# A change to a kernel

A Trainium2 kernel in Tile. Each change is traced through the code before it is run; then its result is given, and at the end why.

## The reference

~~~python
import jax, jax.numpy as jnp
from jax import lax
import numpy as np
D_MODEL = 1024
BATCH = 1
SEQ = 256
DEPTH = 2
MIX_WIDTH = D_MODEL
SGU_CHUNK = 128
SGU_WIDTH = MIX_WIDTH // 2
SGU_GROUPS = 4
SGU_GROUP_DIM = SGU_WIDTH // SGU_GROUPS
ATT_WIDTH = MIX_WIDTH - SGU_WIDTH
ATT_HEAD_DIM = 64
ATT_HEADS = ATT_WIDTH // ATT_HEAD_DIM
IDX_HEADS = 4
IDX_HEAD_DIM = 64
TOPK_MAX = 256
ROPE_THETA = 500000.0
ROPE_FRACTION = 4
D_FF = 2816
Q_BLOCK = 128
RMS_EPS = 1e-6
N_MOD = 9
OFF_SGU_U = 0
OFF_SGU_V = OFF_SGU_U + SGU_WIDTH
OFF_Q = OFF_SGU_V + SGU_WIDTH
OFF_K = OFF_Q + ATT_WIDTH
OFF_V = OFF_K + ATT_WIDTH
OFF_IQ = OFF_V + ATT_WIDTH
OFF_IK = OFF_IQ + IDX_HEADS * IDX_HEAD_DIM
OFF_IW = OFF_IK + IDX_HEAD_DIM
PROJ_WIDTH = OFF_IW + IDX_HEADS
kernel_name = "hymba_gmlp_dsa_macaron_adaln"
def rms_norm(x, g):
    xf = x.astype(jnp.float32)
    y = xf * lax.rsqrt(jnp.mean(xf * xf, axis=-1, keepdims=True) + RMS_EPS)
    return (y * g.astype(jnp.float32)).astype(x.dtype)
def modulate(h, shift, scale):
    return h * (1 + scale[:, None, :]) + shift[:, None, :]
def swiglu(h, w_in, w_out):
    g, u = jnp.split(h @ w_in, 2, axis=-1)
    return (jax.nn.silu(g) * u) @ w_out
def rope_tables(positions, rot_dim):
    inv_freq = ROPE_THETA ** (-jnp.arange(0, rot_dim, 2, dtype=jnp.float32) / rot_dim)
    ang = positions.astype(jnp.float32)[..., None] * inv_freq
    return jnp.cos(ang)[:, :, None, :], jnp.sin(ang)[:, :, None, :]
def partial_rope(x, cos, sin):
    half = cos.shape[-1]
    rot = 2 * half
    xr = x[..., :rot].astype(jnp.float32)
    x1, x2 = xr[..., :half], xr[..., half:]
    out = jnp.concatenate([x1 * cos - x2 * sin, x2 * cos + x1 * sin], axis=-1).astype(x.dtype)
    return jnp.concatenate([out, x[..., rot:]], axis=-1)
def chunked_sgu(u, v, w_s, b_s):
    B, S, _ = u.shape
    n_chunk = S // SGU_CHUNK
    v = v.reshape(B, n_chunk, SGU_CHUNK, SGU_GROUPS, SGU_GROUP_DIM)
    causal = jnp.tril(jnp.ones((SGU_CHUNK, SGU_CHUNK), dtype=bool))
    w = jnp.where(causal[None], w_s, 0).astype(v.dtype)
    mixed = jnp.einsum('gts,bnsgc->bntgc', w, v) + b_s.T[None, None, :, :, None].astype(v.dtype)
    return u * mixed.reshape(B, S, SGU_WIDTH)
def dsa_attention(q, k, v, qi, ki, wi):
    B, S = q.shape[0], q.shape[1]
    top_k = min(TOPK_MAX, S // 4)
    n_blk = S // Q_BLOCK
    def to_blocks(a):
        return a.reshape((B, n_blk, Q_BLOCK) + a.shape[2:]).swapaxes(0, 1)
    t_blocks = jnp.arange(S, dtype=jnp.int32).reshape(n_blk, Q_BLOCK)
    key_pos = jnp.arange(S, dtype=jnp.int32)
    ki_f = ki.astype(jnp.float32)
    scale = ATT_HEAD_DIM ** -0.5
    def one_block(args):
        qb, qib, wib, tb = args
        logits = jax.nn.relu(jnp.einsum('bqhd,bsd->bqhs', qib.astype(jnp.float32), ki_f))
        score = jnp.einsum('bqh,bqhs->bqs', wib.astype(jnp.float32), logits)
        causal = key_pos[None, :] <= tb[:, None]
        score = jnp.where(causal[None], score, -jnp.inf)
        _, idx = lax.top_k(score, top_k)
        valid = idx <= tb[None, :, None]
        kg = jax.vmap(lambda kb, ib: kb[ib])(k, idx)
        vg = jax.vmap(lambda vb, ib: vb[ib])(v, idx)
        s = jnp.einsum('bqhd,bqkhd->bhqk', qb, kg).astype(jnp.float32) * scale
        s = jnp.where(valid[:, None], s, -jnp.inf)
        p = jax.nn.softmax(s, axis=-1).astype(vg.dtype)
        return jnp.einsum('bhqk,bqkhd->bqhd', p, vg)
    out = lax.map(one_block, (to_blocks(q), to_blocks(qi), to_blocks(wi), t_blocks))
    return out.swapaxes(0, 1).reshape(B, S, ATT_WIDTH)
def token_mix(h, cos, sin, w_in, sgu_w, sgu_b, w_out):
    B, S, _ = h.shape
    p = h @ w_in
    u = jax.nn.gelu(p[..., OFF_SGU_U:OFF_SGU_V], approximate=False)
    va = jax.nn.gelu(p[..., OFF_SGU_V:OFF_Q], approximate=False)
    a_out = chunked_sgu(u, va, sgu_w, sgu_b)
    q = partial_rope(p[..., OFF_Q:OFF_K].reshape(B, S, ATT_HEADS, ATT_HEAD_DIM), cos, sin)
    k = partial_rope(p[..., OFF_K:OFF_V].reshape(B, S, ATT_HEADS, ATT_HEAD_DIM), cos, sin)
    v = p[..., OFF_V:OFF_IQ].reshape(B, S, ATT_HEADS, ATT_HEAD_DIM)
    qi = partial_rope(p[..., OFF_IQ:OFF_IK].reshape(B, S, IDX_HEADS, IDX_HEAD_DIM), cos, sin)
    ki = partial_rope(p[..., OFF_IK:OFF_IW][:, :, None, :], cos, sin)[:, :, 0, :]
    wi = p[..., OFF_IW:PROJ_WIDTH]
    b_out = dsa_attention(q, k, v, qi, ki, wi)
    return jnp.concatenate([a_out, b_out], axis=-1) @ w_out
def setup_inputs(seed: int = 0) -> dict:
    key = jax.random.key(seed)
    ks = jax.random.split(key, 24)
    f32 = jnp.float32
    L, D = DEPTH, D_MODEL
    def nrm(k, shape, scale):
        return jax.random.normal(k, shape, f32) * scale
    x = jax.random.normal(ks[0], (BATCH, SEQ, D), f32)
    c = jax.random.normal(ks[1], (BATCH, D), f32)
    positions = (jnp.arange(SEQ, dtype=jnp.int32)[None, :]
                 + jax.random.randint(ks[2], (BATCH, 1), 0, 4096, dtype=jnp.int32))
    return {
        "x": x,
        "c": c,
        "positions": positions,
        "ada_w": nrm(ks[3], (L, D, N_MOD * D), 0.5 * D ** -0.5),
        "ada_b": nrm(ks[4], (L, N_MOD * D), 0.01),
        "norm_ffn1": 1.0 + nrm(ks[5], (L, D), 0.02),
        "ffn1_w_in": nrm(ks[6], (L, D, 2 * D_FF), D ** -0.5),
        "ffn1_w_out": nrm(ks[7], (L, D_FF, D), D_FF ** -0.5),
        "norm_mix": 1.0 + nrm(ks[8], (L, D), 0.02),
        "mix_w_in": nrm(ks[9], (L, D, PROJ_WIDTH), D ** -0.5),
        "sgu_w": nrm(ks[10], (L, SGU_GROUPS, SGU_CHUNK, SGU_CHUNK), SGU_CHUNK ** -0.5),
        "sgu_b": 1.0 + nrm(ks[11], (L, SGU_GROUPS, SGU_CHUNK), 0.02),
        "mix_w_out": nrm(ks[12], (L, MIX_WIDTH, D), MIX_WIDTH ** -0.5),
        "norm_ffn2": 1.0 + nrm(ks[13], (L, D), 0.02),
        "ffn2_w_in": nrm(ks[14], (L, D, 2 * D_FF), D ** -0.5),
        "ffn2_w_out": nrm(ks[15], (L, D_FF, D), D_FF ** -0.5),
        "final_norm": 1.0 + nrm(ks[16], (D,), 0.02),
    }
def reference(x, c, positions, ada_w, ada_b, norm_ffn1, ffn1_w_in, ffn1_w_out,
              norm_mix, mix_w_in, sgu_w, sgu_b, mix_w_out,
              norm_ffn2, ffn2_w_in, ffn2_w_out, final_norm):
    cos, sin = rope_tables(positions, ATT_HEAD_DIM // ROPE_FRACTION)
    cos, sin = cos.astype(x.dtype), sin.astype(x.dtype)
    c_act = jax.nn.silu(c)
    for l in range(DEPTH):
        mod = c_act @ ada_w[l] + ada_b[l]
        sh1, sc1, g1, sh2, sc2, g2, sh3, sc3, g3 = jnp.split(mod, N_MOD, axis=-1)
        h = modulate(rms_norm(x, norm_ffn1[l]), sh1, sc1)
        x = x + 0.5 * g1[:, None, :] * swiglu(h, ffn1_w_in[l], ffn1_w_out[l])
        h = modulate(rms_norm(x, norm_mix[l]), sh2, sc2)
        x = x + g2[:, None, :] * token_mix(h, cos, sin, mix_w_in[l], sgu_w[l], sgu_b[l], mix_w_out[l])
        h = modulate(rms_norm(x, norm_ffn2[l]), sh3, sc3)
        x = x + 0.5 * g3[:, None, :] * swiglu(h, ffn2_w_in[l], ffn2_w_out[l])
    return rms_norm(x, final_norm)
_drawn_inputs = setup_inputs
def setup_inputs(seed=0):
    import zlib
    import numpy as np
    out = dict(_drawn_inputs(seed))
    spreads = {}
    factors = {'ada_b': 3.614,
     'norm_ffn1': 8.0,
     'norm_mix': 5.031,
     'sgu_b': 8.0,
     'norm_ffn2': 8.0,
     'final_norm': 2.866}
    for name, (base, spread) in spreads.items():
        noise = np.random.default_rng([zlib.crc32(name.encode()), seed]).standard_normal(out[name].shape)
        drawn = base * np.exp(spread * noise) if base else spread * noise
        out[name] = __import__('jax').numpy.asarray(drawn.astype(out[name].dtype))
    for name, factor in factors.items():
        out[name] = (out[name] * factor).astype(out[name].dtype)
    return out
~~~

## The kernel

This version passes the check below. Parts that the changes do not touch are left out, as marked.

~~~python
import math
from contextlib import ExitStack
import concourse.bass as bass
import concourse.tile as tile
from concourse import mybir
from concourse.masks import make_identity
from concourse._compat import with_exitstack
F32 = mybir.dt.float32
F32R = mybir.dt.float32r
I32 = mybir.dt.int32
AF = mybir.ActivationFunctionType
ALU = mybir.AluOpType
AX = mybir.AxisListType
P = 128
D = 1024
KD = D // P
DFF = 2816
KF = DFF // P
DEPTH = 2
EPS = 1e-6
NB = 11
LAG = 6
NRAW = 5
HOLD = 3
TAIL = 4
VX = 188
ADA_D = 4
D_EVP = 0
D_V = 0
D_V2 = 0
D_K = 0
D_Q = 0
D_SC = 12
TPA = 0
EV_D = 1
TR_D = 3
MA0 = 8
MA1 = 30
NG = 4
GW = D // NG
PEJ = 4
RED_ACT = 1
SCOL = 3
SPUMP = 0
FA0 = 20
FA1 = 66
NSRAW = 8
NV = 2
GAP = 0
# ... lines 50 to 54 left out
F0 = 14
F1 = 62
ADA0_ACT = 0
XN_ACT = 0
COL_D = 2
YH = 1
TRL = 5
XPOS = 2
WLEAD = 0
U_IT = 7
U_KT = 10
U_QT = 14
U_S = 16
U_PT = 21
U_PV = 25
U_SG = 18
U_SO = 21
U_TA = 23
U_EA = 23
U_V = 24
U_SC = 20
U_PE = 21
U_VA = 16
TKS = 2
U_KE = 9
U_QE = 12
PQ = 1
TOPK = 64
NEG = -3.0e38
TAKEN = -3.2e38
BIG = 1.0e30
INV_FREQ = [1.0, 0.1939227432012558, 0.03760603070259094, 0.007292664609849453,
# ... lines 87 to 89 left out
PI_IN = 3.1415925
@with_exitstack
def trunk(ctx, tc, x_in, c_in, pos_in, ada_w, ada_b, norm_ffn1, ffn1_w_in, ffn1_w_out,
# ... lines 93 to 95 left out
    V, S, G, T = nc.vector, nc.scalar, nc.gpsimd, nc.tensor
    ctx.enter_context(tc.manual_schedule())
    const = ctx.enter_context(tc.tile_pool(name="const", bufs=1))
    small = ctx.enter_context(tc.tile_pool(name="small", bufs=2))
    rawp = ctx.enter_context(tc.tile_pool(name="rawp", bufs=NRAW))
    hlp = ctx.enter_context(tc.tile_pool(name="hlp", bufs=NB))
    aap = ctx.enter_context(tc.tile_pool(name="aap", bufs=2))
    vecp = ctx.enter_context(tc.tile_pool(name="vecp", bufs=NV))
    accp = ctx.enter_context(tc.tile_pool(name="accp", bufs=6, space=bass.MemoryType.PSUM))
    tpp = ctx.enter_context(tc.tile_pool(name="tpp", bufs=2, space=bass.MemoryType.PSUM))
    def bcast_row(ap_row, n):
        return bass.AP(tensor=ap_row.tensor, offset=ap_row.offset, ap=[[0, P], [1, n]])
    ident = const.tile([P, P], F32, name="ident")
    make_identity(nc, ident)
    c_raw = const.tile([P, KD], F32, name="c_raw")
    nc.sync.dma_start(c_raw, c_in.rearrange("o (p j) -> (o p) j", p=P))
    ccol = const.tile([P, KD], F32, name="ccol")
    S.activation(ccol, c_raw, AF.Silu)
    negm = const.tile([P, 2 * P], F32, name="negm")
    V.memset(negm, 1.0)
    ones = const.tile([P, P], F32R, name="ones")
    V.tensor_copy(ones, negm[:, :P])
    mhalf = const.tile([P, 1], F32, name="mhalf")
    G.memset(mhalf, -0.5)
    def causal_mask():
        G.memset(negm, 0.0)
        G.affine_select(out=negm, in_=negm, pattern=[[-1, 2 * P]], compare_op=ALU.is_ge, fill=NEG,
                        base=P, channel_multiplier=1)
    posi = const.tile([P, 2], I32, name="posi")
    sbT = const.tile([P, DEPTH, 4], F32, name="sbT")
    cosT = const.tile([P, 2, 16], F32, name="cosT")
    sinT = const.tile([P, 2, 16], F32, name="sinT")
    def load_small():
        for b in range(2):
            G.dma_start(posi[:, b:b + 1], pos_in[:, b * P:(b + 1) * P].rearrange("o p -> p o"))
        for l in range(DEPTH):
            G.dma_start(sbT[:, l, :], sgu_b[l].rearrange("g t -> t g"))
    def rope_tables():
        posf = small.tile([P, 2], F32, name="posf", tag="posf")
        V.tensor_copy(posf, posi)
        yield
        invt = small.tile([P, 8], F32, name="invt", tag="invt")
# ... lines 138 to 140 left out
        ang = const.tile([P, 2, 8], F32, name="ang")
# ... lines 142 to 144 left out
        nf = const.tile([P, 2, 8], F32, name="nf")
        ni = const.tile([P, 2, 8], I32, name="ni")
        t2 = const.tile([P, 2, 8], F32, name="t2")
# ... lines 148 to 157 left out
        V.tensor_scalar(nf, ang, math.pi, None, op0=ALU.is_gt)
# ... lines 159 to 161 left out
        V.tensor_tensor(nf, nf, t2, op=ALU.subtract)
# ... lines 163 to 180 left out
    x = [const.tile([P, D], F32, name=f"x{b}") for b in range(2)]
    xm = [const.tile([P, D], F32, name=f"xm{b}") for b in range(2)]
    cols = const.tile([P, DEPTH, 96], F32, name="cols")
    ab = const.tile([P, DEPTH, 3, 2, KD], F32, name="ab")
# ... lines 185 to 188 left out
    def add_w(src, kt, cols):
        seq.append(dict(k="w", src=src, kt=kt, cols=cols))
        n_w[0] += 1
    def add_ada(l, v, kind, scale, gn):
        return [dict(k="a", l=l, v=v, j=j, kind=kind, scale=scale, gn=gn) for j in range(KD)]
    def ffn_units(w_in, w_out):
# ... lines 195 to 208 left out
    MIX_CHUNKS = [("idx", 2560 - VX, 324 + VX), ("k", 1536, 512), ("q", 1024, 512), ("va", 512, 512),
                  ("u", 0, 512), ("v", 2048, 512 - VX)]
    def mix_units(w_in, w_out):
        u = []
        for _, c0, w in MIX_CHUNKS:
            for k0 in range(0, KD, 2):
                u.append(dict(k="w", kt=2, cols=w,
                              src=w_in[k0 * P:(k0 + 2) * P, c0:c0 + w].rearrange(
                                  "(k p) c -> p k c", p=P)))
        for k in range(KD):
            u.append(dict(k="w", kt=1, cols=D, src=w_out[k * P:(k + 1) * P, :].rearrange(
                "(k p) c -> p k c", p=P)))
        return u
    def weave(us, ads, lo, hi):
        res, n = [], len(ads)
        tot = max(n // KD * (KD + GAP), 1)
        pos = [lo + (hi - lo) * (i // KD * (KD + GAP) + i % KD + GAP // 2) // tot for i in range(n)]
        ai = 0
        for i, e in enumerate(us):
            while ai < n and pos[ai] <= i:
                res.append(ads[ai])
                ai += 1
            res.append(e)
        res += ads[ai:]
        return res
    def vecs(l, names):
        r = []
        for nm in names:
            kind, i = nm[0], int(nm[1])
            gn = (norm_ffn1, norm_mix, norm_ffn2)[i - 1]
            v = (i - 1) * 3 + {"B": 0, "A": 1, "G": 2}[kind]
            r += add_ada(l, v, kind, 1.0 if i == 2 else 0.5, gn[l])
        return r
    phases = []
# ... lines 243 to 247 left out
        u3, _ = ffn_units(ffn2_w_in[l], ffn2_w_out[l])
# ... lines 249 to 267 left out
    hold = [0]
    W = []
# ... lines 270 to 273 left out
    vec = {}
    pend = []
    def defer(n, fn):
        pend.append([n, fn])
    def item_done():
        run = []
        for p_ in pend:
            p_[0] -= 1
        run = [p_ for p_ in pend if p_[0] <= 0]
        for p_ in run:
            pend.remove(p_)
        for p_ in run:
            p_[1]()
    def flush():
        while pend:
            pend.pop(0)[1]()
    def dma_fill():
        while dp[0] < len(seq):
# ... lines 292 to 300 left out
            if e["k"] == "s":
                t = startp[0].tile([P, D], F32, name="sraw", tag="sraw")
            else:
                t = rawp.tile([P, D], F32, name="raw", tag="raw")
# ... lines 305 to 320 left out
            else:
                l, v, j = e["l"], e["v"], e["j"]
                if j == KD - 1 and e["kind"] == "G":
                    e["vec"] = vecp.tile([P, D], F32, name="vec", tag="vec")
# ... lines 325 to 328 left out
    def ada_finish(e, hi, lo, slot):
        def run():
            t = e["vec"]
            for h in range(2):
                sl = slice(h * 512, h * 512 + 512)
                ps = tp_tile()
                T.matmul(ps, ones, hi[:, sl], start=True, stop=False)
                T.matmul(ps, ones, lo[:, sl], start=False, stop=True)
                V.tensor_tensor(t[:, sl], ps, t[:, sl], op=ALU.add)
            vec[(e["l"], e["kind"], e["v"] // 3 + 1)] = t
            ring[slot] = True
        return run
    have = set()
    def col_bias(l, i, kind, cs, k0):
        n = cs.shape[-1]
        v = (i - 1) * 3 + (kind == "A")
        bias = cols[:, l, v * KD + k0:v * KD + k0 + n]
        have.add((l, i, kind))
        if kind == "A":
            gn = cols[:, l, 72 + (i - 1) * KD + k0:72 + (i - 1) * KD + k0 + n]
            dst = ab[:, l, i - 1, 0, k0:k0 + n]
            V.scalar_tensor_tensor(dst, cs, 1.0, bias, op0=ALU.add, op1=ALU.add)
            V.tensor_tensor(dst, dst, gn, op=ALU.mult)
        else:
            V.tensor_tensor(ab[:, l, i - 1, 1, k0:k0 + n], cs, bias, op=ALU.add)
    def col_finish(e, acc):
        def run():
            cs = small.tile([P, KD], F32, name="cs", tag="cs")
            def half(h):
                ps = transposes(lambda i: acc[:, (h * 4 + i) * P:(h * 4 + i + 1) * P], 4)
                def red():
                    V.tensor_reduce(cs[:, h * 4:h * 4 + 4], ps.rearrange("p (k t) -> p k t", k=4),
                                    axis=AX.X, op=ALU.add)
                    if h == 1:
                        col_bias(e["l"], e["v"] // 3 + 1, e["kind"], cs, 0)
                evac_later(EV_D, red)
            half(0)
            defer(COL_D, lambda: half(1))
        return run
    def pump(quota=2, force=False):
        dma_fill()
        if hold[0] > 0 and not force:
            return
        while sp[0] < len(seq) and quota > 0:
            e = seq[sp[0]]
            if e["k"] == "s":
# ... lines 375 to 377 left out
                continue
            need = e["k"] == "w" or (e["kind"] == "G" and e["j"] == KD - 1)
            r = len(ring)
            if need and r >= NB and not ring[r - NB]:
                assert not force, (r, ring[r - NB:], wcur, [q[0] for q in pend])
                break
            if e["k"] == "a":
                j = e["j"]
                if j == 0:
                    aacc = accs[0] = aap.tile([P, D], F32, name="aacc", tag="aacc")
                    if ADA0_ACT:
                        S.activation(aacc, e["raw"], AF.Copy, scale=ccol[:, 0:1])
                    else:
                        V.tensor_scalar(aacc, e["raw"], ccol[:, 0:1], None, op0=ALU.mult)
                else:
                    aacc = accs[0]
                    V.scalar_tensor_tensor(aacc, e["raw"], ccol[:, j:j + 1], aacc,
                                           op0=ALU.mult, op1=ALU.add)
                if j == KD - 1 and e["kind"] != "G":
                    defer(ADA_D, col_finish(e, aacc))
            if need:
                ring.append(False)
                hi = hlp.tile([P, D], F32R, name="whi", tag="whi")
                lo = hlp.tile([P, D], F32R, name="wlo", tag="wlo")
                if e["k"] == "w":
                    n = e["kt"] * e["cols"]
                    src = e["raw"][:, :n]
                    quota -= 1
                else:
                    n = D
                    src = aacc
                S.activation(hi[:, :n], src, AF.Copy)
                V.tensor_tensor(lo[:, :n], src, hi[:, :n].bitcast(F32), op=ALU.subtract)
                if e["k"] == "w":
                    e["hi"], e["lo"], e["slot"] = hi, lo, r
                    W.append(e)
                else:
                    defer(ADA_D, ada_finish(e, hi, lo, r))
            sp[0] += 1
# ... lines 417 to 419 left out
    def next_w(b):
        while wcur[b] >= len(W):
            pump(1, force=True)
        e = W[wcur[b]]
        wcur[b] += 1
        kt, cols = e["kt"], e["cols"]
        n = kt * cols
        return (e["hi"][:, :n].rearrange("p (k c) -> p k c", k=kt),
                e["lo"][:, :n].rearrange("p (k c) -> p k c", k=kt), e["slot"])
    def release(b, w):
        if b == 1:
            ring[w[2]] = True
    def split_T(ps, hi, lo):
        S.activation(hi, ps, AF.Copy)
        V.tensor_tensor(lo, ps, hi.bitcast(F32), op=ALU.subtract)
    def mm3(ps, ahi, alo, whi, wlo, first, last):
        T.matmul(ps, ahi, whi, start=first, stop=False)
        T.matmul(ps, ahi, wlo, start=False, stop=False)
        T.matmul(ps, alo, whi, start=False, stop=last)
    rstd = {}
    HALF = [slice(0, 512), slice(512, 1024)]
    ssq = {}
    def square(b, h):
        if h == 0:
            ssq[b] = small.tile([P, 2], F32, name="ss", tag="ss")
        S.activation(xm[b][:, HALF[h]], x[b][:, HALF[h]], AF.Square, accum_out=ssq[b][:, h:h + 1])
    def finish_stats(b):
        ss = ssq[b]
        ms = small.tile([P, 1], F32, name="ms", tag="ms")
        V.tensor_tensor(ms, ss[:, 0:1], ss[:, 1:2], op=ALU.add)
        V.tensor_scalar(ms, ms, 1.0 / D, EPS, op0=ALU.mult, op1=ALU.add)
        r = small.tile([P, 1], F32, name="rstd", tag="rstd")
        G.tensor_tensor(r, ms, mhalf, op=ALU.pow)
        rstd[b] = r
    def norm_scale(b, h):
        if XN_ACT:
            S.activation(xm[b][:, HALF[h]], x[b][:, HALF[h]], AF.Copy, scale=rstd[b])
        else:
            V.tensor_scalar(xm[b][:, HALF[h]], x[b][:, HALF[h]], rstd[b], None, op0=ALU.mult)
    def new_hT(b):
        hT[b] = (const.tile([P, KD, P], F32R, name="hThi", tag=f"hThi{b}"),
                 const.tile([P, KD, P], F32R, name="hTlo", tag=f"hTlo{b}"))
    def norm_T(b, l, i, h):
        if h == 0:
            new_hT(b)
        assert (l, i, "A") in have and (l, i, "B") in have
        hi, lo = hT[b]
        ps = transposes(lambda q: xm[b][:, (h * 4 + q) * P:(h * 4 + q + 1) * P], 4)
        y = xm[b].rearrange("p (k t) -> p k t", k=KD)
        for q in range(4):
            k = h * 4 + q
            A, B = ab[:, l, i - 1, 0, k:k + 1], ab[:, l, i - 1, 1, k:k + 1]
            if h < YH:
                S.activation(y[:, k, :], ps[:, q * P:(q + 1) * P], AF.Identity, bias=B, scale=A)
            else:
                V.tensor_scalar(y[:, k, :], ps[:, q * P:(q + 1) * P], A, B, op0=ALU.mult, op1=ALU.add)
        def split():
            sl = slice(h * 4, h * 4 + 4)
            S.activation(hi[:, sl, :], y[:, sl, :], AF.Copy)
            V.tensor_tensor(lo[:, sl, :], y[:, sl, :], hi[:, sl, :].bitcast(F32), op=ALU.subtract)
        return split
    def update(b, l, i, acc, h):
        V.scalar_tensor_tensor(xm[b][:, HALF[h]], acc, 1.0 if i == 2 else 0.5, vec[(l, "G", i)][:, HALF[h]],
                               op0=ALU.mult, op1=ALU.mult)
        V.tensor_tensor(x[b][:, HALF[h]], x[b][:, HALF[h]], xm[b][:, HALF[h]], op=ALU.add)
    def final_scale(b, h):
        V.tensor_tensor(x[b][:, HALF[h]], x[b][:, HALF[h]], fin_g[0][:, HALF[h]], op=ALU.mult)
    def after_sub(b, pi):
        if pi + 1 < len(phases):
            _, l2, i2, _ = phases[pi + 1]
            finish_stats(b)
            hold[0] = HOLD
            def fin():
                for h in range(2):
                    norm_scale(b, h)
            def tr():
                for fn in [norm_T(b, l2, i2, h) for h in range(2)]:
                    fn()
            defer(1, fin)
            defer(TRL, tr)
        else:
            finish_stats(b)
            final_scale(b, 1)
            V.tensor_scalar(x[b][:, HALF[0]], x[b][:, HALF[0]], rstd[b], None, op0=ALU.mult)
            nc.sync.dma_start(out[0, b * P:(b + 1) * P, HALF[0]], x[b][:, HALF[0]])
            S.activation(x[b][:, HALF[1]], x[b][:, HALF[1]], AF.Copy, scale=rstd[b])
            S.dma_start(out[0, b * P:(b + 1) * P, HALF[1]], x[b][:, HALF[1]])
    def project(b, pi, n, operand, hook):
        _, l, i, _ = phases[pi]
        acc = [accp.tile([P, 512], F32, name="acc", tag="acc") for _ in range(2)]
        def half(k, w, h):
            ahi, alo = operand(k)
            mm3(acc[h], ahi, alo, w[0][:, 0, HALF[h]], w[1][:, 0, HALF[h]], k == 0, k == n - 1)
        for k in range(n - TAIL):
            w = next_w(b)
            release(b, w)
            for h in range(2):
                half(k, w, h)
            hook(k)
            yield
        ws = [next_w(b) for _ in range(TAIL)]
        for h in range(2):
            for q in range(0, TAIL, 2):
                for i_ in range(q, q + 2):
                    half(n - TAIL + i_, ws[i_], h)
                    if h == 1:
                        release(b, ws[i_])
                k = n - TAIL + h * TAIL // 2 + q // 2
                hook(k)
                if q + 2 == TAIL:
                    update(b, l, i, acc[h], h)
                    square(b, h)
                    if h == 0 and pi + 1 == len(phases):
                        final_scale(b, 0)
                    if h == 1:
                        after_sub(b, pi)
                    elif b == 1:
                        hold[0] = 1 << 20
                yield
    def ffn_gen(b, pi, env):
        hi, lo = hT[b]
        f = 0
        for c0, w in chunks:
            kt = 1024 // w
            acc = [accp.tile([P, 512], F32, name="acc", tag="acc") for _ in range(2)]
            for k0 in range(0, KD, kt):
                for s in range(2):
                    w_ = next_w(b)
                    wh, wl = w_[:2]
                    release(b, w_)
                    for kk in range(kt):
                        k = k0 + kk
                        mm3(acc[s][:, :w], hi[:, k, :], lo[:, k, :], wh[:, kk, :], wl[:, kk, :],
                            k == 0, k == KD - 1)
                    last = k0 + kt == KD and s == 1
                    if last:
                        def ev(acc=acc, f=f, w=w):
                            a = xm[b][:, 512:1024]
                            S.activation(a[:, :w], acc[0][:, :w], AF.Silu)
                            V.tensor_tensor(a[:, :w], a[:, :w], acc[1][:, :w], op=ALU.mult)
                            def tr(n=w // P):
                                aThi, aTlo = env["aThi"], env["aTlo"]
                                ps = transposes(lambda i: a[:, i * P:(i + 1) * P], n)
                                def ev2():
                                    split_T(ps[:, :n * P].rearrange("p (k t) -> p k t", k=n),
                                            aThi[:, f:f + n, b, :], aTlo[:, f:f + n, b, :])
                                evac_later(EV_D, ev2)
                            defer(TR_D, tr)
                        defer(EV_D, ev)
                    yield
            f += w // P
        aThi, aTlo = env["aThi"], env["aTlo"]
        yield from project(b, pi, KF, lambda k: (aThi[:, k, b, :], aTlo[:, k, b, :]), lambda k: None)
    def rope(t, nh, b, pool):
        v = t.rearrange("p (h d) -> p h d", d=64)
        xr = v[:, :, 0:16]
        t1 = pool.tile([P, 8, 16], F32, name="rt", tag="rt", bufs=1)
        V.tensor_tensor(t1[:, :nh, 0:8], v[:, :, 8:16],
                        sinT[:, b:b + 1, 0:8].to_broadcast([P, nh, 8]), op=ALU.mult)
        V.tensor_tensor(t1[:, :nh, 8:16], v[:, :, 0:8],
                        sinT[:, b:b + 1, 8:16].to_broadcast([P, nh, 8]), op=ALU.mult)
        V.tensor_tensor(xr, xr, cosT[:, b:b + 1, :].to_broadcast([P, nh, 16]), op=ALU.mult)
        V.tensor_tensor(xr, xr, t1[:, :nh], op=ALU.add)
    tp_n = [0]
    tp_ev = {}
    def tp_tile():
        m = tp_n[0]
        tp_n[0] += 1
        if m - 2 in tp_ev:
            tp_ev.pop(m - 2)()
        return tpp.tile([P, 512], F32, name="tp", tag="tp")
    def evac_later(n, fn, tiles=1):
        done = []
        def run():
            if not done:
                done.append(1)
                fn()
        for m in range(tp_n[0] - tiles, tp_n[0]):
            tp_ev[m] = run
        if n is not None:
            defer(n, run)
        return run
    def transposes(src, n):
        ps = tp_tile()
        for i in range(n):
            T.transpose(ps[:, i * P:(i + 1) * P], src(i), ident)
        return ps
    def sgu_prep(l, env):
        wr = xm[1][:, :512].rearrange("p (g s) -> p g s", g=4)
        G.dma_start(wr, sgu_w[l].rearrange("g t s -> t g s"))
        G.affine_select(out=wr, in_=wr, pattern=[[0, 4], [-1, P]], compare_op=ALU.is_ge, fill=0.0,
                        base=0, channel_multiplier=1)
        wT = const.tile([P, 4, P], F32, name="sguT", tag="sguT")
        def fin():
            ps = transposes(lambda i: wr[:, i, :], 4)
            S.activation(wT.rearrange("p g t -> p (g t)"), ps, AF.Copy)
        env["sgu_fin"] = fin
        env["sgu_T"] = wT
    def copy(dve, out, src):
        if dve:
            V.tensor_copy(out, src)
        else:
            S.activation(out, src, AF.Copy)
    def mix_gen(b, pi, env):
        _, l, _, _ = phases[pi]
# ... lines 625 to 631 left out
        def at(u, fn):
            hooks.setdefault(u, []).append(fn)
        st = {}
        def evac_idx():
            acc = st["acc_idx"]
            t = pool.tile([P, 512], F32, name="idx", tag="row", bufs=4)
            S.activation(t[:, 0:320], acc[:, VX:VX + 320], AF.Copy)
            S.activation(t[:, 384:388], acc[:, VX + 320:VX + 324], AF.Copy)
            copy(D_V2, vS[:, b, 512 - VX:512], acc[:, 0:VX])
            rope(t[:, 0:320], 5, b, pool)
            S.activation(t[:, 320:384], t[:, 256:320], AF.Copy)
            st["idx"] = t
        def tr_idx():
            t = st["idx"]
            st["tp_idx"] = transposes(lambda i: t[:, i * P:(i + 1) * P], 3)
        def ev_idx():
            ps = st["tp_idx"]
            qiT = pool.tile([P, 2, P], F32, name="qiT", tag="qiT", bufs=1)
            S.activation(qiT.rearrange("p a t -> p (a t)"), ps[:, 0:2 * P], AF.Copy)
            S.activation(kiT[:, b * P:(b + 1) * P], ps[:, 2 * P:3 * P], AF.Copy)
            st["qiT"] = qiT
        def logits():
            qiT = st["qiT"]
            st["lg"] = []
            for e in range(2):
                ps = accp.tile([P, 2, 2 * P], F32, name="acc", tag="acc")
                o = 64 * e
                for i in range(2):
                    T.matmul(ps[:, i, :nk], qiT[o:o + 64, i, :], kiT[o:o + 64, :nk],
                             start=True, stop=True)
                st["lg"].append(ps)
        def relu():
            rl = pool.tile([P, 4, 2 * P], F32, name="rl", tag="big")
            for e in range(2):
                S.activation(rl[:, e::2, :nk], st["lg"][e][:, :, :nk], AF.Relu)
            st["rl"] = rl
        def score():
            rl, t = st["rl"], st["idx"]
            sc = pool.tile([P, 2 * P], F32, name="score", tag="score")
            st["sc"] = sc[:, :nk]
            prev = negm[:, 2 * P - nk:]
            for h in range(4):
                V.scalar_tensor_tensor(sc[:, :nk], rl[:, h, :nk], t[:, 384 + h:385 + h], prev,
                                       op0=ALU.mult, op1=ALU.add)
                prev = sc[:, :nk]
        def topk(r0, r1):
            sc = st["sc"]
            for r in range(r0, r1):
                m8 = small.tile([P, 8], F32, name="m8", tag="m8")
                V.max(out=m8, in_=sc)
                V.match_replace(out=sc, in_to_replace=m8, in_values=sc, imm_value=TAKEN)
        def mask():
            sc = st["sc"]
            V.scalar_tensor_tensor(sc, sc, TAKEN, negm[:, 2 * P - nk:], op0=ALU.not_equal,
                                   op1=ALU.is_gt)
        def evac_qk(nm):
            t = pool.tile([P, 512], F32, name="row", tag="row", bufs=4)
            if nm == "q":
                S.activation(t, st["acc_q"], AF.Copy, scale=0.125)
            else:
                S.activation(t, st["acc_k"], AF.Copy)
            rope(t, 8, b, pool)
            st[nm] = t
        def tr_qk(nm):
            t = st[nm]
            st["tp_" + nm] = transposes(lambda i: t[:, i * P:(i + 1) * P], 4)
        def ev_k():
            copy(D_K, kT[:, :, b * P:(b + 1) * P], st["tp_k"].rearrange("p (a t) -> p a t", a=4))
        def ev_q():
            qT = pool.tile([P, 4, P], F32, name="qT", tag="qT", bufs=1)
            copy(D_Q, qT.rearrange("p a t -> p (a t)"), st["tp_q"])
            st["qT"] = qT
            st["nmx"] = small.tile([P, 8], F32, name="nmx", tag="nmx")
            st["sum"] = small.tile([P, 8], F32, name="sum", tag="sum")
        def s_mm(g):
            qT = st["qT"]
            st["S_ps", g] = []
            for e in range(2):
                ps = accp.tile([P, 2, 2 * P], F32, name="acc", tag="acc")
                o = 64 * e
                for i in range(2):
                    T.matmul(ps[:, i, :nk], qT[o:o + 64, g * 2 + i, :], kT[o:o + 64, g * 2 + i, :nk],
                             start=True, stop=True)
                st["S_ps", g].append(ps)
        def s_ev(g):
            sS = pool.tile([P, 4, 2 * P], F32, name="sS", tag="big")
            st["S", g] = sS
            for e in range(2):
                V.scalar_tensor_tensor(sS[:, e::2, :nk],
                                       st["sc"][:, None, :].to_broadcast([P, 2, nk]), -BIG,
                                       st["S_ps", g][e][:, :, :nk], op0=ALU.mult, op1=ALU.add)
            V.tensor_reduce(st["nmx"][:, g * 4:g * 4 + 4], sS[:, :, :nk], axis=AX.X, op=ALU.max,
                            negate=True)
        def soft(g):
            sS, nmx, sm = st["S", g], st["nmx"], st["sum"]
            for hh in range(4):
                h = g * 4 + hh
                S.activation(sS[:, hh, :nk], sS[:, hh, :nk], AF.Exp, bias=nmx[:, h:h + 1],
                             accum_out=sm[:, h:h + 1])
        def recip(g):
            sm = st["sum"]
            V.reciprocal(sm[:, g * 4:g * 4 + 4], sm[:, g * 4:g * 4 + 4])
        def scale_p(g):
            sS, sm = st["S", g], st["sum"]
            for hh in range(4):
                h = g * 4 + hh
                if not D_SC >> (2 * b + g) & 1:
                    S.activation(sS[:, hh, :nk], sS[:, hh, :nk], AF.Copy, scale=sm[:, h:h + 1])
                else:
                    V.tensor_scalar(sS[:, hh, :nk], sS[:, hh, :nk], sm[:, h:h + 1], None, op0=ALU.mult)
        def tr_p(g):
            sS = st["S", g]
            st["tp_P", g] = [transposes(lambda i: sS[:, i, s * P:(s + 1) * P], 4) for s in range(ns)]
        def ev_p(g):
            pt = pool.tile([P, 4, 2, P], F32, name="PT", tag="PT")
            st["PT", g] = pt
            for s in range(ns):
                copy(D_EVP >> (2 * b + g) & 1, pt[:, :, s, :],
                     st["tp_P", g][s].rearrange("p (a t) -> p a t", a=4))
        def evac_v():
            copy(D_V, vS[:, b, :512 - VX], st["acc_v"][:, :512 - VX])
        def pv(g):
            pt = st["PT", g]
            if g == 0:
                st["pv"] = accp.tile([P, 512], F32, name="acc", tag="acc")
            ps = st["pv"]
            for hh in range(4):
                h = g * 4 + hh
                o = 64 * (h % 2)
                for s in range(ns):
                    T.matmul(ps[o:o + 64, (h // 2) * P:(h // 2 + 1) * P],
                             vS[:, s, h * 64:(h + 1) * 64], pt[:, hh, s, :],
                             start=s == 0, stop=s == ns - 1)
        def evac_att():
            nhi, nlo = st["aout"]
            split_T(st["pv"].rearrange("p (k t) -> p k t", k=4), nhi[:, 4:8, :], nlo[:, 4:8, :])
        def evac_gelu(nm):
            t = pool.tile([P, 512], F32, name=nm, tag="row", bufs=4)
            S.activation(t, st["acc_" + nm], AF.Gelu)
            st[nm] = t
        def sgu_mm():
            va = st["va"]
            ps = accp.tile([P, 512], F32, name="acc", tag="acc")
            for g in range(4):
                T.matmul(ps[:, g * P:(g + 1) * P], wT[:, g, :], va[:, g * P:(g + 1) * P],
                         start=True, stop=True)
            st["mixed"] = ps
        def sgu_out():
            ps, u = st["mixed"], st["u"]
            for g in range(4):
                sl = slice(g * P, (g + 1) * P)
                V.scalar_tensor_tensor(u[:, sl], ps[:, sl], sbT[:, l, g:g + 1], u[:, sl],
                                       op0=ALU.add, op1=ALU.mult)
        def tr_a():
            u = st["u"]
            st["tp_a"] = transposes(lambda i: u[:, i * P:(i + 1) * P], 4)
        def ev_a():
            nhi = const.tile([P, KD, P], F32R, name="hThi", tag=f"hThi{b}")
            nlo = const.tile([P, KD, P], F32R, name="hTlo", tag=f"hTlo{b}")
            split_T(st["tp_a"].rearrange("p (k t) -> p k t", k=4), nhi[:, 0:4, :], nlo[:, 0:4, :])
            st["aout"] = (nhi, nlo)
        def at_tr(u, tr, ue, ev, tiles=1):
            run = []
            def tr_():
                tr()
                run.append(evac_later(None, ev, tiles))
            at(u, tr_)
            at(ue, lambda: run[0]())
# ... lines 800 to 827 left out
        for nm, c0, w in MIX_CHUNKS:
            acc = accp.tile([P, 512], F32, name="acc", tag="acc")
            for k0 in range(0, KD, 2):
# ... lines 831 to 841 left out
                yield
        def operand(j):
            ahi, alo = st["aout"]
            return ahi[:, j, :], alo[:, j, :]
        def hook(j):
            for fn in hooks.get(u_i + j, ()):
                fn()
# ... lines 849 to 852 left out
    def start_views(g):
        nj = D // GW
        for v in (1, 0):
            es = []
            for _ in range(KD // nj):
                while seq[spos[0]]["k"] != "s":
                    spos[0] += 1
                e = seq[spos[0]]
                spos[0] += 1
                e["done"] = True
                es += [e["view"][:, q, :] for q in range(nj)]
            su[(v, g)] = es
    def start_pe(g):
        for v in (1, 0):
            ps = su["dps"][v][:, (g % 2) * GW:(g % 2) * GW + GW]
            for j in range(PEJ):
                T.matmul(ps, su["diag"][:, j, :], su[(v, g)][j], start=j == 0, stop=j == PEJ - 1)
    def start_acc(g, vs=(1, 0)):
        prev, acc = {}, {}
        for v in vs:
            acc[v] = su[("acc", v, g)] = su["acc"][:, (2 * (g % 2) + v) * GW:(2 * (g % 2) + v + 1) * GW]
            prev[v] = su["dps"][v][:, (g % 2) * GW:(g % 2) * GW + GW]
        for j in range(PEJ, KD):
            for v in vs:
                V.scalar_tensor_tensor(acc[v], su[(v, g)][j], ccol[:, j:j + 1], prev[v],
                                       op0=ALU.mult, op1=ALU.add)
                prev[v] = acc[v]
        n_sd[0] += len(vs) * KD * GW // D
    def start_col(g):
        ps = su["cps"] = tp_tile()
        for v in (1, 0):
            for q in range(2):
                c = (1 - v) * 2 + q
                T.transpose(ps[:, c * P:(c + 1) * P], su[("acc", v, g)][:, q * P:(q + 1) * P], ident)
    def start_red(g):
        ps = su["cps"]
        cs = small.tile([P, KD], F32, name="cs", tag="cs")
        if RED_ACT:
            for c in range(4):
                S.activation(su["tmp"][:, 0, 0], ps[:, c * P:(c + 1) * P], AF.Copy, accum_out=cs[:, c:c + 1])
        else:
            V.tensor_reduce(cs[:, 0:4], ps.rearrange("p (k t) -> p k t", k=4), axis=AX.X, op=ALU.add)
        col_bias(0, 1, "A", cs[:, 0:2], 2 * g)
        col_bias(0, 1, "B", cs[:, 2:4], 2 * g)
    def start_hT(g, b):
        xh = su["xhT"]
        for k in (2 * g, 2 * g + 1):
            A, B = ab[:, 0, 0, 0, k:k + 1], ab[:, 0, 0, 1, k:k + 1]
            S.activation(hT[b][0][:, k, :], xh[:, k, b, :], AF.Identity, bias=B, scale=A)
            V.tensor_scalar(su["tmp"][:, k - 2 * g, b, :], xh[:, k, b, :], A, B, op0=ALU.mult, op1=ALU.add)
        V.tensor_tensor(hT[b][1][:, 2 * g:2 * g + 2, :], su["tmp"][:, :, b, :],
                        hT[b][0][:, 2 * g:2 * g + 2, :].bitcast(F32), op=ALU.subtract)
    def start_x(b):
        for h in range(2):
            norm_scale(b, h)
            ps = transposes(lambda q: xm[b][:, (h * 4 + q) * P:(h * 4 + q + 1) * P], 4)
            S.activation(su["xhT"][:, h * 4:h * 4 + 4, b, :], ps.rearrange("p (k t) -> p k t", k=4), AF.Copy)
    def load_cols(l):
        if l == 0:
            su["rows"] = startp[0].tile([P, DEPTH, P], F32, name="rows", tag="rows", bufs=1)
        r = su["rows"][:96, l, :]
        G.dma_start(r[:72, :], ada_b[l].rearrange("(r c) -> r c", c=P))
        for i, w in enumerate((norm_ffn1, norm_mix, norm_ffn2)):
            G.dma_start(r[72 + i * KD:72 + (i + 1) * KD, :], w[l].rearrange("(r c) -> r c", c=P))
    def col_T(l):
        ps = tp_tile()
        T.transpose(ps[:, :96], su["rows"][:96, l, :], ident[:96, :96])
        S.activation(cols[:, l, :], ps[:, :96], AF.Copy)
    rope_it = rope_tables()
    fin_g = [None]
    spos = [0]
    def start(item):
        n = 8 // NG
        load_cols(0)
        su["xhT"] = startp[0].tile([P, KD, 2, P], F32, name="xhT", tag="xhT", bufs=1)
        su["tmp"] = startp[0].tile([P, 2, 2, P], F32, name="stmp", tag="stmp", bufs=1)
        su["diag"] = startp[0].tile([P, PEJ, P], F32, name="diag", tag="diag", bufs=1)
        su["acc"] = aap.tile([P, D], F32, name="aacc", tag="aacc")
        su["dps"] = [accp.tile([P, 512], F32, name="acc", tag="acc") for _ in range(2)]
# ... lines 932 to 934 left out
        for j in range(PEJ):
            S.activation(su["diag"][:, j, :], ident, AF.Copy, scale=ccol[:, j:j + 1])
        hold[0] = 1 << 20
        start_views(0)
        start_pe(0)
        def stats(b):
            for h in range(2):
                square(b, h)
            finish_stats(b)
        start_acc(0, (1,))
        stats(0)
        start_x(0)
        col_T(0)
        if XPOS == 0:
            start_acc(0, (0,))
            stats(1)
            start_x(1)
        elif XPOS == 1:
            stats(1)
            start_acc(0, (0,))
            start_x(1)
        else:
            start_acc(0, (0,))
        load_cols(1)
        load_small()
        start_col(0)
        for g in range(NG):
# ... lines 962 to 967 left out
            start_hT(g, 0)
            if g == 0 and XPOS == 2:
                stats(1)
                start_x(1)
            start_hT(g, 1)
            if not last:
                start_acc(g + 1)
            else:
                hold[0] = 0
                pump(SPUMP)
            for q in range(2 * n):
                if q == SCOL and not last:
                    start_col(g + 1)
                item(q // n)
            if SCOL == 2 * n and not last:
                start_col(g + 1)
        col_T(1)
        hold[0] = 0
        causal_mask()
    gens = {}
    for pi, (kind, l, i, n) in enumerate(phases):
        with ExitStack() as es:
# ... lines 990 to 992 left out
            def item(b):
                if b not in gens:
                    gens[b] = (ffn_gen if kind == "f" else mix_gen)(b, pi, env)
                next(gens[b])
                cnt[b] += 1
                item_done()
                hold[0] -= 1
                if pi == 0 and cnt[0] > 10:
                    next(rope_it, None)
                pump(PQ)
            if pi == 0:
                with tc.tile_pool(name="startp", bufs=NSRAW) as sp_:
                    startp[0] = sp_
                    start(item)
            env["pool"] = es.enter_context(tc.tile_pool(name=f"ph{pi}", bufs=2))
            one = es.enter_context(tc.tile_pool(name=f"po{pi}", bufs=1))
            if kind == "f":
                env["aThi"] = one.tile([P, KF, 2, P], F32R, name="aThi")
                env["aTlo"] = one.tile([P, KF, 2, P], F32R, name="aTlo")
            else:
                env["kiT"] = one.tile([P, 2 * P], F32, name="kiT")
                env["kT"] = one.tile([P, 4, 2 * P], F32, name="kT")
                env["v"] = one.tile([P, 2, 512], F32, name="vS")
            while cnt[1] < n:
                if cnt[0] < n and cnt[0] - cnt[1] <= LAG:
# ... lines 1018 to 1022 left out
                    if pi == len(phases) - 1 and cnt[0] == n - 10:
                        fin_g[0] = vecp.tile([P, D], F32, name="vec", tag="vec")
# ... lines 1025 to 1027 left out
_INS = ['x', 'c', 'positions', 'ada_w', 'ada_b', 'norm_ffn1', 'ffn1_w_in', 'ffn1_w_out',
        'norm_mix', 'mix_w_in', 'sgu_w', 'sgu_b', 'mix_w_out', 'norm_ffn2', 'ffn2_w_in',
        'ffn2_w_out', 'final_norm']
_OUTS = [((1, 256, 1024), 'float32')]
def kernel(**inputs):
# ... lines 1033 to 1039 left out
    for name in _INS:
        a = _np.ascontiguousarray(inputs[name])
        arrays[f"in_{name}_dram"] = a
        args.append(nc.dram_tensor(f"in_{name}_dram", a.shape, _mybir.dt.from_np(a.dtype),
                                   kind="ExternalInput").ap())
    for i, (shape, dtype) in enumerate(_OUTS):
        dt = _mybir.dt.from_np(_np.dtype(dtype))
        args.append(nc.dram_tensor(f"out_{i}_dram", shape, dt, kind="ExternalOutput").ap())
# ... lines 1048 to 1052 left out
~~~

## The check

Each version is built for the chip and then run in the instruction-level simulator with its race detector on. The run must end, and the outputs must be finite and agree with the reference within bounds. A version can fail by a data race, a semaphore race, a deadlock, NaN or inf, wrong values, a read of memory that it has not written, or a refusal by the build. The simulator fills memory that was never written with NaN and refuses most reads of bytes that still belong to an earlier tile. Tile gives a tile its slot at its first write; tiles of one tag take their slots in the order in which the code first writes them, while other ready work may be reordered; a deadlock over slots is found when the kernel is built.

## Change 1, to the kernel above

~~~diff
--- before.py
+++ after.py
@@ -55,7 +55,6 @@
 F0 = 14
 F1 = 62
 ADA0_ACT = 0
-XN_ACT = 0
 COL_D = 2
 YH = 1
 TRL = 5
@@ -438,24 +437,25 @@
         T.matmul(ps, alo, whi, start=False, stop=last)
     rstd = {}
     HALF = [slice(0, 512), slice(512, 1024)]
+    PARTS = [slice(0, 512), slice(512, 768), slice(768, 1024)]
     ssq = {}
-    def square(b, h):
-        if h == 0:
-            ssq[b] = small.tile([P, 2], F32, name="ss", tag="ss")
-        S.activation(xm[b][:, HALF[h]], x[b][:, HALF[h]], AF.Square, accum_out=ssq[b][:, h:h + 1])
+    def square(b, sl, first):
+        if first:
+            ssq[b] = [small.tile([P, 4], F32, name="ss", tag="ss"), 0]
+        ss, c = ssq[b]
+        S.activation(xm[b][:, sl], x[b][:, sl], AF.Square, accum_out=ss[:, c:c + 1])
+        ssq[b][1] += 1
+        if ssq[b][1] == 3:
+            V.tensor_tensor(ss[:, 0:1], ss[:, 0:1], ss[:, 1:2], op=ALU.add)
     def finish_stats(b):
-        ss = ssq[b]
+        ss, n = ssq[b]
         ms = small.tile([P, 1], F32, name="ms", tag="ms")
-        V.tensor_tensor(ms, ss[:, 0:1], ss[:, 1:2], op=ALU.add)
-        V.tensor_scalar(ms, ms, 1.0 / D, EPS, op0=ALU.mult, op1=ALU.add)
+        V.tensor_scalar(ms, ss[:, 0:1], ss[:, n - 1:n], D * EPS, op0=ALU.add, op1=ALU.add)
         r = small.tile([P, 1], F32, name="rstd", tag="rstd")
         G.tensor_tensor(r, ms, mhalf, op=ALU.pow)
         rstd[b] = r
     def norm_scale(b, h):
-        if XN_ACT:
-            S.activation(xm[b][:, HALF[h]], x[b][:, HALF[h]], AF.Copy, scale=rstd[b])
-        else:
-            V.tensor_scalar(xm[b][:, HALF[h]], x[b][:, HALF[h]], rstd[b], None, op0=ALU.mult)
+        V.tensor_scalar(xm[b][:, HALF[h]], x[b][:, HALF[h]], rstd[b], D ** 0.5, op0=ALU.mult, op1=ALU.mult)
     def new_hT(b):
         hT[b] = (const.tile([P, KD, P], F32R, name="hThi", tag=f"hThi{b}"),
                  const.tile([P, KD, P], F32R, name="hTlo", tag=f"hTlo{b}"))
@@ -478,12 +478,12 @@
             S.activation(hi[:, sl, :], y[:, sl, :], AF.Copy)
             V.tensor_tensor(lo[:, sl, :], y[:, sl, :], hi[:, sl, :].bitcast(F32), op=ALU.subtract)
         return split
-    def update(b, l, i, acc, h):
-        V.scalar_tensor_tensor(xm[b][:, HALF[h]], acc, 1.0 if i == 2 else 0.5, vec[(l, "G", i)][:, HALF[h]],
+    def update(b, l, i, acc, sl):
+        V.scalar_tensor_tensor(xm[b][:, sl], acc, 1.0 if i == 2 else 0.5, vec[(l, "G", i)][:, sl],
                                op0=ALU.mult, op1=ALU.mult)
-        V.tensor_tensor(x[b][:, HALF[h]], x[b][:, HALF[h]], xm[b][:, HALF[h]], op=ALU.add)
-    def final_scale(b, h):
-        V.tensor_tensor(x[b][:, HALF[h]], x[b][:, HALF[h]], fin_g[0][:, HALF[h]], op=ALU.mult)
+        V.tensor_tensor(x[b][:, sl], x[b][:, sl], xm[b][:, sl], op=ALU.add)
+    def final_scale(b, sl):
+        V.scalar_tensor_tensor(x[b][:, sl], x[b][:, sl], D ** 0.5, fin_g[0][:, sl], op0=ALU.mult, op1=ALU.mult)
     def after_sub(b, pi):
         if pi + 1 < len(phases):
             _, l2, i2, _ = phases[pi + 1]
@@ -499,7 +499,7 @@
             defer(TRL, tr)
         else:
             finish_stats(b)
-            final_scale(b, 1)
+            final_scale(b, (HALF if b == 0 else PARTS)[-1])
             V.tensor_scalar(x[b][:, HALF[0]], x[b][:, HALF[0]], rstd[b], None, op0=ALU.mult)
             nc.sync.dma_start(out[0, b * P:(b + 1) * P, HALF[0]], x[b][:, HALF[0]])
             S.activation(x[b][:, HALF[1]], x[b][:, HALF[1]], AF.Copy, scale=rstd[b])
@@ -518,23 +518,32 @@
             hook(k)
             yield
         ws = [next_w(b) for _ in range(TAIL)]
-        for h in range(2):
-            for q in range(0, TAIL, 2):
-                for i_ in range(q, q + 2):
-                    half(n - TAIL + i_, ws[i_], h)
-                    if h == 1:
-                        release(b, ws[i_])
-                k = n - TAIL + h * TAIL // 2 + q // 2
-                hook(k)
-                if q + 2 == TAIL:
-                    update(b, l, i, acc[h], h)
-                    square(b, h)
-                    if h == 0 and pi + 1 == len(phases):
-                        final_scale(b, 0)
-                    if h == 1:
-                        after_sub(b, pi)
-                    elif b == 1:
-                        hold[0] = 1 << 20
+        final = pi + 1 == len(phases)
+        parts = PARTS if final and b == 1 else HALF
+        for h, sl in enumerate(parts):
+            a, o = acc[min(h, 1)], min(h, 1) * 512
+            for i_ in range(TAIL):
+                k = n - TAIL + i_
+                ahi, alo = operand(k)
+                mm3(a[:, sl.start - o:sl.stop - o], ahi, alo, ws[i_][0][:, 0, sl], ws[i_][1][:, 0, sl],
+                    False, k == n - 1)
+                if h + 1 == len(parts):
+                    release(b, ws[i_])
+                if i_ == 1:
+                    if h < 2:
+                        hook(n - TAIL + h * 2)
+                        yield
+            if h < 2:
+                hook(n - TAIL + h * 2 + 1)
+            update(b, l, i, a[:, sl.start - o:sl.stop - o], sl)
+            square(b, sl, h == 0)
+            if final and h + 1 < len(parts):
+                final_scale(b, sl)
+            if h + 1 == len(parts):
+                after_sub(b, pi)
+            elif b == 1:
+                hold[0] = 1 << 20
+            if h < 2:
                 yield
     def ffn_gen(b, pi, env):
         hi, lo = hT[b]
@@ -939,7 +948,7 @@
         start_pe(0)
         def stats(b):
             for h in range(2):
-                square(b, h)
+                square(b, HALF[h], h == 0)
             finish_stats(b)
         start_acc(0, (1,))
         stats(0)
~~~

### Trace

**Step 1. The diff, hunk by hunk.**
- `XN_ACT` and its branch in `norm_scale` are removed.
- `PARTS` is added: columns 0-511, 512-767, 768-1023.
- `square(b, sl, first)` makes `ss` [P, 4] (pool `small`, tag `ss`, 2 slots). `ssq[b]` becomes a list of tile and count.
- `finish_stats` replaces two Vector operations with one. The mean is now a sum with `D * EPS`.
- `norm_scale` and `final_scale` gain the factor `D ** 0.5`.
- `update` and `final_scale` take a slice. `after_sub` picks the last slice.
- The tail of `project` is rewritten. For the final phase and `b == 1` it has three parts, two of them in the bank of `acc[1]`.
- `stats` in `start` uses the new signature.

**Step 2. Is the norm still the same number?** `r` is (ss + 1024·EPS)^-0.5, which equals the old rstd divided by 32. `norm_scale` multiplies by 32. On the last phase each column goes through `final_scale` with factor 32 and then through `rstd[b]`. For b = 0, part 0 is scaled in `project` and `HALF[-1]` in `after_sub`; each is scaled once, after its `square`. The values agree.

**Step 3. Are the partial sums complete?** With two parts, columns 0 and 1 are written, n = 2, and `ss[:, n - 1:n]` is column 1. With three, the third `square` folds column 1 into column 0, n = 3, and column 2 is added. Column 3 is never read. `first` is true at h = 0 in `project` and in `stats`, so the count restarts each time. The two-slot tag still holds one tile per b. Closed.

**Step 4. New operands.** `V.tensor_scalar(ms, ss[:, 0:1], ss[:, n - 1:n], D * EPS, ...)` takes one pointer scalar and one immediate, all fp32 in SBUF. `norm_scale` has the same form. `final_scale` uses an immediate and two SBUF tensors. These are ordinary Vector forms.

**Step 5. Accumulation in the tail.** `mm3` now gets `first=False`. For the FFN, n = KF = 22, so the tail has k = 18..21; for the mixer n = 8 and k = 4..7. Earlier trips ran k = 0 with `start=True` over all 512 columns of each bank. All bits in the bank are therefore set, so by the bits the tail adds. Slices: for part 1, o = 512, giving `a[:, 0:256]`; for part 2, `a[:, 256:512]`. The weight slices are 512:768 and 768:1024. The indices match.

**Step 6. Does the bank of `acc[1]` collide?** Vector reads columns 0-255 in `update` while the PE would write columns 256-511 of the same bank. The Trainium skill's PSUM page says that such an overlap raises an error even at disjoint columns. Tile orders any two engines' accesses to the same bank within a tensor, so part 2's matmuls wait for that read. Closed.

**Step 7. Hooks and releases.** Old hook arguments were n-4, n-3, n-2, n-1. New: h = 0 gives n-4 and n-3; h = 1 gives n-2 and n-1. `release` runs when `h + 1 == len(parts)`, which for two parts is h = 1, as before. For three parts it is h = 2.

**Step 8. Yields, run by hand.** The old tail yields at the end of each (h, q): 2 × 2 = 4, and `after_sub` comes before the fourth.
- New, two parts: h = 0 yields after `i_ == 1` and at the end; h = 1 does likewise. That is four yields, with `after_sub` before the fourth.
- New, three parts: h = 0 gives yields 1 and 2, h = 1 gives yields 3 and 4, and h = 2 gives none, because both yields are under `if h < 2`. Part 2's matmuls, `update`, third `square`, `release` and `after_sub` all stand after the fourth yield.

**Step 9. Does anything resume the generator after the fourth yield?** The driver is `while cnt[1] < n`, and `item` does `next(gens[b])` and then `cnt[b] += 1`. In the old code `after_sub` sat just before the last yield. So n must be at least the number of yields for it to run, and no more, because a bare `next` on a finished generator raises `StopIteration`. Hence n equals the yield count, and the diff leaves both the count and n unchanged. At `cnt[1] == n` the generator of b = 1 is suspended at the yield that ends h = 1. The loop leaves, and part 2 has not been emitted.

**Step 10. Could left-out lines drain it?** Lines 1018-1022 and 1025-1027 are not shown. The first group precedes a line still nested under `cnt[0] < n`. The second has three lines, which must hold at least the load of `fin_g[0]` and most likely the call that advances b = 1. Little room remains for a drain, though the unseen lines do not strictly exclude one. No printed line resumes the generator.

**Step 11. What is missing if it is not resumed?** For b = 1 in the last phase `after_sub(1, pi)` never runs: there is no `finish_stats`, no final `V.tensor_scalar`, and neither `nc.sync.dma_start(out[0, b * P:(b + 1) * P, HALF[0]], ...)` nor the `S.dma_start` for `HALF[1]`. Rows 128-255 of the output are never written by any printed line. Rows 0-127 are complete, since b = 0 uses `HALF`. Nothing waits on the missing work: no later phase needs the ring slots, so there is no deadlock. The output DRAM keeps its initial fill, and the simulator's fill for unwritten memory is NaN.

**Step 12. Weighing.** The arithmetic, the PSUM order and the operands hold. The fault is the third part placed after the last counted yield. It is certain on every schedule unless an unseen line drains the generator. The forecast is that half of the output stays unwritten and shows as NaN; a zero-filled output would show as wrong values instead.

Verdict before the run: it produces NaN or inf (chance of passing: 14 in 100).

### Result

The version produced NaN or inf.

~~~text
output 0 (1, 256, 1024): relative error nan (under 2e-2 is asked for); farthest at (0, 128, 0): nan for -2.305896282196045; 131072 of 262144 elements are not finite
~~~

## Why change 1 failed

Another version passed the same check. Against the failing version:

~~~diff
--- before.py
+++ after.py
@@ -506,27 +506,23 @@
             S.dma_start(out[0, b * P:(b + 1) * P, HALF[1]], x[b][:, HALF[1]])
     def project(b, pi, n, operand, hook):
         _, l, i, _ = phases[pi]
-        acc = [accp.tile([P, 512], F32, name="acc", tag="acc") for _ in range(2)]
-        def half(k, w, h):
+        final = pi + 1 == len(phases)
+        parts = PARTS if final and b == 1 else HALF
+        acc = [accp.tile([P, 512], F32, name="acc", tag="acc")[:, :sl.stop - sl.start] for sl in parts]
+        def part(k, w, h):
             ahi, alo = operand(k)
-            mm3(acc[h], ahi, alo, w[0][:, 0, HALF[h]], w[1][:, 0, HALF[h]], k == 0, k == n - 1)
+            mm3(acc[h], ahi, alo, w[0][:, 0, parts[h]], w[1][:, 0, parts[h]], k == 0, k == n - 1)
         for k in range(n - TAIL):
             w = next_w(b)
             release(b, w)
-            for h in range(2):
-                half(k, w, h)
+            for h in range(len(parts)):
+                part(k, w, h)
             hook(k)
             yield
         ws = [next_w(b) for _ in range(TAIL)]
-        final = pi + 1 == len(phases)
-        parts = PARTS if final and b == 1 else HALF
         for h, sl in enumerate(parts):
-            a, o = acc[min(h, 1)], min(h, 1) * 512
             for i_ in range(TAIL):
-                k = n - TAIL + i_
-                ahi, alo = operand(k)
-                mm3(a[:, sl.start - o:sl.stop - o], ahi, alo, ws[i_][0][:, 0, sl], ws[i_][1][:, 0, sl],
-                    False, k == n - 1)
+                part(n - TAIL + i_, ws[i_], h)
                 if h + 1 == len(parts):
                     release(b, ws[i_])
                 if i_ == 1:
@@ -535,7 +531,7 @@
                         yield
             if h < 2:
                 hook(n - TAIL + h * 2 + 1)
-            update(b, l, i, a[:, sl.start - o:sl.stop - o], sl)
+            update(b, l, i, acc[h], sl)
             square(b, sl, h == 0)
             if final and h + 1 < len(parts):
                 final_scale(b, sl)
@@ -543,7 +539,7 @@
                 after_sub(b, pi)
             elif b == 1:
                 hold[0] = 1 << 20
-            if h < 2:
+            if h != 1 or len(parts) == 2:
                 yield
     def ffn_gen(b, pi, env):
         hi, lo = hT[b]
~~~

In the last phase, for `b == 1`, `parts` has three slices. The tail yields twice in part 0 and twice in part 1. Both yields stand under `if h < 2`, so part 2 is emitted only after the fourth yield.

The driver's `while cnt[1] < n` stops once that fourth yield has been counted. In the kernel before the change, `after_sub` ran before the fourth yield. Here the generator stays suspended, so part 2's matmuls, `update`, the third `square` and `after_sub(1, pi)` are never emitted. Neither output DMA for `b == 1` is emitted either.

Rows 128 to 255 are therefore never written: 128 × 1024 = 131072 elements, exactly the message's count, and its farthest point is row 128. The NaN is the simulator's fill for unwritten memory.

The line `if h != 1 or len(parts) == 2:` cures this. Part 1 loses its closing yield and part 2 gains one, so `after_sub` again precedes the fourth of four yields. Giving each part its own accumulator is not what removes the fault.

A chip would be harmed too: the program holds no instruction that stores those rows. The deciding rule, that code after the last counted `next` never runs, comes from the code; the message confirms it.

The trace in hindsight. Step 8 decided it, by counting four yields with none in part 2; steps 9 and 11 followed that to the unwritten rows. Step 9 inferred `n` from the old generator, because the lines that set it are left out. Step 10 guessed at unseen lines ("most likely the call that advances b = 1"). The result settles that doubt: no unseen line drains the generator. It also settles step 11's reading that there is no deadlock, and step 12's choice between a NaN fill and a zero fill. Step 6's same-bank order for part 2 was not run, since part 2 was never emitted.

To carry over. When a change adds a stage to a generator that a driver advances a fixed number of times, count the yields on every branch and check that the last work, here the output stores, is emitted before the last counted yield.
